# A change to a kernel

A Trainium2 kernel in Tile. Each change is traced through the code before it is run; then its result is given, and at the end why.

## The inputs

From the reference program:

~~~python
D_MODEL = 1024
BATCH = 1
SEQ = 1024
DEPTH = 2
CHUNK = 64
Q_BLOCK = 128
N_MIXERS = 2
N_A_LAYERS = (DEPTH + 1) // 2
N_B_LAYERS = DEPTH // 2
FOX_HEADS = 16
FOX_HEAD_DIM = D_MODEL // FOX_HEADS
GLA_HEADS = 4
GLA_DK = D_MODEL // 2
GLA_DV = D_MODEL
GLA_HK = GLA_DK // GLA_HEADS
GLA_HV = GLA_DV // GLA_HEADS
GLA_RANK = 16
GLA_TAU = 16.0
FFN_HIDDEN = int(math.ceil(8 * D_MODEL / 3 / 256) * 256)
N_MOD = 6
EPS = 1e-6
kernel_name = "fox_gla_adaln_hybrid_trunk"
_drawn_inputs = setup_inputs
def setup_inputs(seed: int = 0) -> dict:
    key = jax.random.key(seed)
    ks = jax.random.split(key, 20)
    f32 = jnp.float32
    def nrm(k, shape, fan_in, mult=1.0):
        return jax.random.normal(k, shape, f32) * (mult * fan_in ** -0.5)
    D = D_MODEL
    fox_cols = 3 * D + FOX_HEADS
    gla_cols = 2 * GLA_DK + 2 * GLA_DV + GLA_RANK
    return {
        "x": jax.random.normal(ks[0], (BATCH, SEQ, D), f32),
        "c": jax.random.normal(ks[1], (BATCH, D), f32),
        "ada_w": nrm(ks[2], (DEPTH, D, N_MOD * D), D, 0.5),
        "ada_b": 0.01 * jax.random.normal(ks[3], (DEPTH, N_MOD * D), f32),
        "norm1_g": 1.0 + 0.02 * jax.random.normal(ks[4], (DEPTH, D), f32),
        "norm2_g": 1.0 + 0.02 * jax.random.normal(ks[5], (DEPTH, D), f32),
        "ffn_w_in": nrm(ks[6], (DEPTH, D, 2 * FFN_HIDDEN), D),
        "ffn_w_out": nrm(ks[7], (DEPTH, FFN_HIDDEN, D), FFN_HIDDEN),
        "fox_w_in": nrm(ks[8], (N_A_LAYERS, D, fox_cols), D),
        "fox_b_f": jax.random.uniform(ks[9], (N_A_LAYERS, FOX_HEADS), f32, 1.0, 4.0),
        "fox_w_out": nrm(ks[10], (N_A_LAYERS, D, D), D),
        "gla_w_in": nrm(ks[11], (N_B_LAYERS, D, gla_cols), D),
        "gla_w_a2": nrm(ks[12], (N_B_LAYERS, GLA_RANK, GLA_DK), GLA_RANK),
        "gla_b_a": 0.1 * jax.random.normal(ks[13], (N_B_LAYERS, GLA_DK), f32),
        "gla_g_o": 1.0 + 0.02 * jax.random.normal(ks[14], (N_B_LAYERS, GLA_DV), f32),
        "gla_w_out": nrm(ks[15], (N_B_LAYERS, GLA_DV, D), GLA_DV),
        "final_g": 1.0 + 0.02 * jax.random.normal(ks[16], (D,), f32),
    }
def setup_inputs(seed=0):
    import zlib
    import numpy as np
    out = dict(_drawn_inputs(seed))
    spreads = {}
    factors = {'ada_b': 3.433,
     'norm1_g': 6.463,
     'norm2_g': 6.647,
     'gla_b_a': 5.56,
     'gla_g_o': 8.0,
     'final_g': 2.865}
    for name, (base, spread) in spreads.items():
        noise = np.random.default_rng([zlib.crc32(name.encode()), seed]).standard_normal(out[name].shape)
        drawn = base * np.exp(spread * noise) if base else spread * noise
        out[name] = __import__('jax').numpy.asarray(drawn.astype(out[name].dtype))
    for name, factor in factors.items():
        out[name] = (out[name] * factor).astype(out[name].dtype)
    return out
~~~

## The kernel

This version passes the check below. Parts that the changes do not touch are left out, as marked.

~~~python
from collections import deque
from contextlib import ExitStack, contextmanager
import concourse.bass as bass
import concourse.tile as tile
from concourse import mybir
from concourse._compat import with_exitstack
from concourse.masks import make_identity
F32 = mybir.dt.float32
FR = mybir.dt.float32r
BF16 = mybir.dt.bfloat16
I32 = mybir.dt.int32
AF = mybir.ActivationFunctionType
ALU = mybir.AluOpType
P = 128
S = 1024
D = 1024
ND = D // P
HALF = 512
# ... lines 19 to 25 left out
class Ring:
# ... lines 27 to 30 left out
    def __call__(self, shape, dtype, name):
# ... lines 32 to 34 left out
        return self.pool.tile(shape, dtype, tag=s, name=f"{name}_{s}_{self.n}")
class Pair:
    def __init__(self, hi, lo):
        self.hi, self.lo = hi, lo
@with_exitstack
def trunk(ctx, tc, x, c, ada_w, ada_b, norm1_g, norm2_g, ffn_w_in, ffn_w_out,
# ... lines 41 to 46 left out
    big = ctx.enter_context(tc.tile_pool(name="big", bufs=1))
    psp = ctx.enter_context(tc.tile_pool(name="psp", bufs=1, space=bass.MemoryType.PSUM))
# ... lines 49 to 57 left out
    class Cycle:
        def __init__(self, v):
            self.v, self.i = v, -1
        def __call__(self, *_):
            self.i += 1
            return self.v[self.i % len(self.v)]
    class Views:
        def __init__(self, slots, n, shape, nm, dtype=F32):
            self.v = []
            for s in slots:
                t = big.tile([P, n] + shape, dtype, tag=s, name=f"{nm}_{s}")
                self.v += [t[:, i] for i in range(n)]
            self.i = 0
        def __call__(self, *_):
            r = self.v[self.i % len(self.v)]
            self.i += 1
            return r
    def hsl(hf):
        if hf < 2:
            return slice(hf * HALF, (hf + 1) * HALF)
        return slice(hf * 256, (hf + 1) * 256)
# ... lines 79 to 82 left out
    def run(g):
        for _ in g:
            pass
# ... lines 86 to 96 left out
    def weave(a, ta, b, tb, lags=None):
        ca = cb = 0.0
        a_on = b_on = True
        bb = nc.cur_bb.bb.instructions
        hist = {e: [] for e in lags or ()}
        while a_on or b_on:
            n = len(bb)
            if a_on and (not b_on or ca * tb <= cb * ta):
                r = next(a, None)
                a_on = r is not None
                ca += r or 0.0
                for e, h in hist.items():
                    new = [i for i in bb[n:] if i.engine == ENG[e]]
                    h.append(new[-1] if new else h[-1] if h else None)
            else:
                r = next(b, None)
                b_on = r is not None
                cb += r or 0.0
                for e, h in hist.items():
                    if len(h) > lags[e] and h[-1 - lags[e]] is not None:
                        for i in bb[n:]:
                            if i.engine == ENG[e]:
                                tc.add_manual_dep(i, h[-1 - lags[e]].name, mybir.DependencyInfo(
                                    mybir.DependencyClass.NoSync, mybir.DependencyReason.DATA), reason="order")
# ... lines 121 to 134 left out
    def split(hi, lo, src):
        nc.scalar.copy(hi, src)
        nc.vector.tensor_sub(lo, src, hi.bitcast(F32))
# ... lines 138 to 142 left out
    def enter_ffn():
        sl = list(ws.q)
        opr_["r"], opr_["sg"], opr_["keep"] = Ring(big, sl[:6]), sl[6:], False
        ex = Views(ex_sl, 2, [HALF], "ex").v
# ... lines 147 to 150 left out
        opr_["x"] = Views(list(wr.q), 2, [HALF], "xv").v
# ... lines 152 to 159 left out
    def load_w(src, name, ws=ws, later=False):
# ... lines 161 to 166 left out
        hi, lo, rw = flat(w.hi), flat(w.lo), flat(raw)
# ... lines 168 to 170 left out
        def parts(his=(0, 1), los=(0, 1, 2, 3)):
            for i in his:
                cs = slice(i * n // 2, (i + 1) * n // 2)
                with behind("A"):
                    nc.scalar.copy(hi[:, cs], rw[:, cs])
            for i in los:
                cs = slice(i * n // 4, (i + 1) * n // 4)
                with behind("G" if i < 3 else "D"):
                    (nc.gpsimd if i < 3 else nc.vector).tensor_sub(lo[:, cs], rw[:, cs], hi[:, cs].bitcast(F32))
# ... lines 180 to 209 left out
    def sum16(out, t, ps):
        nc.scalar.copy(t, ps[32:48, :])
        nc.vector.tensor_add(out, ps[0:16, :], t)
    class Weights:
        def __init__(self, loads):
            self.loads = deque(loads)
            self.got = deque()
            self.depth = 3
        def next(self):
            while self.loads and len(self.got) < self.depth:
                f, *a = self.loads.popleft()
                self.got.append(f(*a))
            return self.got.popleft()
    def mm3(ps, ah, al, bh, bl, start, stop):
        nc.tensor.matmul(ps, ah, bh, start=start, stop=False)
        nc.tensor.matmul(ps, ah, bl, start=False, stop=False)
        nc.tensor.matmul(ps, al, bh, start=False, stop=stop)
    def proj(ps, w, hs, hf):
        cs = hsl(hf)
        for k in range(8):
            mm3(ps, w.hi[:, k, :], w.lo[:, k, :], hs[k].hi[:, cs], hs[k].lo[:, cs], k == 0, k == 7)
            yield 0.65
    def proj_tok(ps, w2, hs, t):
        ts_ = psl(t)
        for k in range(8):
            w = w2[k // 4]
            mm3(ps, hs[k].hi[:, ts_], hs[k].lo[:, ts_], w.hi[:, k % 4, :], w.lo[:, k % 4, :], k == 0, k == 7)
# ... lines 237 to 241 left out
    take = lambda n: [fr.popleft() for _ in range(n)]
    xr = Ring(big, take(8))
    adr_sl = take(6)
    sqv = Views(take(1), 2, [D], "sq", BF16).v
# ... lines 246 to 250 left out
    yv = Views(mrows[2:], 2, [HALF], "y0")
    mrows = Views(mrows[:1], 8, [P], "mrows").v
    wst = Ring(big, take(5))
    acc2 = Views(take(1), 2, [2, 256], "acc2")
# ... lines 255 to 325 left out
    def last_of(e):
        return next(i for i in reversed(nc.cur_bb.bb.instructions) if i.engine == ENG[e])
# ... lines 328 to 332 left out
    def ada_end(l, j, acc):
        mp = pj([P, 2, 4], F32, f"mp{l}{j}")
# ... lines 335 to 359 left out
    def ada_steps(l, j, acc, raw_of, nt, ahead):
# ... lines 361 to 368 left out
        for _ in range(ahead):
# ... lines 370 to 390 left out
    class Pace:
# ... lines 392 to 394 left out
        def __call__(self, t):
            self.at += t
            while self.q and self.at >= 0:
                w = next(self.q[0], None)
# ... lines 399 to 407 left out
    ada0, ada0p, ada1 = Pace(), Pace(), Pace()
    def ada1_queue(js, acc, raws_):
        r = Cycle(raws_)
        for j in js:
            ada1.q.append(ada_steps(1, j, acc, r, 2, len(raws_) - 1))
# ... lines 413 to 478 left out
    def x_tr(hf, tp, i, vector):
        ps = (xt1r if hf else xt0r)([P, 2, 256], F32, f"xr{hf}{tp}{i}")
# ... lines 481 to 483 left out
        if (hf, i) not in xTs:
            xTs[(hf, i)] = big.tile([P, 2, HALF], F32, tag=(xb_sl if hf else xa_sl)[i], name=f"xT{hf}{i}")
        (nc.vector.tensor_copy if vector else nc.scalar.copy)(
            xTs[(hf, i)][:, :, 256 * tp:256 * tp + 256], ps)
    def x_spill(hf):
        for i in range(4):
            nc.sync.dma_start(xT_d[2 * i:2 * i + 2, :, hsl(hf)].rearrange("a p t -> p a t"), xTs[(hf, i)])
# ... lines 491 to 502 left out
    def rb_copy():
        t = big.tile([P, HALF], F32, tag=rb_sl, name="rbs")
        nc.scalar.copy(t, rbs[0])
        rbs.append(t)
    def h_mul(d):
        y = xps[d] = yv()
        nc.vector.tensor_mul(y, xTs[(1, d // 2)][:, d % 2], rbs[-1])
    def h_mod(d, hf, vector=True):
        hi = hT[d].hi[:, hsl(hf)]
        src = xps.pop(d)
        y = ys_[(d, hf)] = src if hf else yv()
        for o in (hi, y):
# ... lines 515 to 518 left out
    def h_lo(d, hf):
        hi, lo = hT[d].hi[:, hsl(hf)], hT[d].lo[:, hsl(hf)]
        nc.vector.tensor_sub(lo, ys_.pop((d, hf)), hi.bitcast(F32))
    def last_ins():
        return nc.cur_bb.bb.instructions[-1]
    def first_acc(hf):
        return [(w, bank(3 * hf + i, [P, HALF], f"{nm}s{hf}"))
                for i, (nm, w) in enumerate((("f", wf), ("q", wq0), ("k", wk0)))]
    def first_k(d, hf, acc, parts=(0, 1)):
        hi, lo = hT[d].hi[:, hsl(hf)], hT[d].lo[:, hsl(hf)]
        (_, f), (wq, q), (wk, k) = acc
        if 0 in parts:
            nc.tensor.matmul(f, wf[:, d, :], hi, start=d == 0, stop=False)
            for w, ps in ((wq, q), (wk, k)):
                nc.tensor.matmul(ps, w.hi[:, d, :], hi, start=d == 0, stop=False)
                nc.tensor.matmul(ps, w.lo[:, d, :], hi, start=False, stop=False)
        if 1 in parts:
            nc.tensor.matmul(f, wf[:, d, :], lo, start=False, stop=d == 7)
            for w, ps in ((wq, q), (wk, k)):
                nc.tensor.matmul(ps, w.hi[:, d, :], lo, start=False, stop=d == 7)
# ... lines 539 to 542 left out
    SPM, RBM = (3, 4)
# ... lines 544 to 559 left out
    def norm_half(xs, ss, hs, l, hf, psr, tmp, rest=None):
        rb = rms_rows(ss, f"{l}0{hf}", psr)
        gates = [(SPM, sp_ins[-1]), (RBM, last_ins())]
        cs = hsl(hf)
        def parts(k, y):
            hi, lo = hs[k].hi[:, cs], hs[k].lo[:, cs]
            if k % 2 == 0:
                nc.scalar.activation(hi, y, AF.Identity, bias=mcol(l, 0, k))
                nc.vector.scalar_tensor_tensor(lo, y, mcol(l, 0, k), hi.bitcast(F32),
                                               op0=ALU.add, op1=ALU.subtract)
            else:
                nc.scalar.activation(y, y, AF.Identity, scale=acol(l, 0, k), bias=mcol(l, 0, k))
                nc.scalar.copy(hi, y)
                nc.gpsimd.tensor_sub(lo, y, hi.bitcast(F32))
# ... lines 574 to 583 left out
        return gates
# ... lines 585 to 619 left out
    sr, tr, orr, pj = ps_rings(2, 3, 1, 2)
# ... lines 621 to 624 left out
    def qk_tiles(p):
# ... lines 626 to 633 left out
        return {nm: big.tile([P, S], FR, tag=sl, name=f"{nm}{p}") for nm, sl in at.items()}
    def q_evac(ps, t, hf):
        cs = hsl(hf)
# ... lines 637 to 643 left out
    def k_evac(ps, t, hf):
        cs = hsl(hf)
# ... lines 646 to 648 left out
        nc.scalar.copy(KA[0:64, cs], ps[0:64, :])
        nc.scalar.copy(KB[64:128, cs], ps[64:128, :])
        nc.scalar.copy(KA[64:128, cs], ps[0:64, :])
        nc.scalar.copy(KB[0:64, cs], ps[64:128, :])
        nc.vector.tensor_sub(KLA[0:64, cs], ps[0:64, :], KA[0:64, cs].bitcast(F32))
        nc.vector.tensor_sub(KLB[64:128, cs], ps[64:128, :], KB[64:128, cs].bitcast(F32))
    def w_loads(wmat, lo, w=P):
        return [(load_w, wmat[:, lo:lo + w], f"w{lo}_")]
    def v_loads(wmat, lo):
        return [(load_w, wmat[psl(k0, 4), lo:lo + 256], f"wv{lo}_{k0}") for k0 in (0, 4)]
    def out_loads(wmat, k0, kc):
        mw = 1024 // kc
        return [(load_w, wmat[psl(k0, kc), m0:m0 + mw], f"wo{k0}_{m0}") for m0 in range(0, D, mw)]
# ... lines 662 to 670 left out
    def depth(gr):
        return 4 if gr[0] < 2 else OD
    def op_raw(l, gr, abs_, ring=0):
        if not opr_:
            enter_ffn()
        n = depth(gr)
        if gr[0] < 0:
            w, cols, k0 = Wg, gr[1:], 0
        else:
            c0 = (gr[0] * FH if gr[0] < 2 else 0) + gr[1] * 2 * P
            cols = (c0, c0 + P)
            k0 = 0 if gr[0] < 2 else 2 * OD * (gr[0] - 2)
            w = (ffn_w_in if gr[0] < 2 else ffn_w_out)[l]
        for ab in abs_:
            r = raw_view(ring)[:, 0:n * P].rearrange("p (k m) -> p k m", k=n)
            c1 = cols[ab[0]]
            if gr[0] < 2:
# ... lines 688 to 691 left out
            raws.setdefault(gr, {})[ab] = r
    def op_block(l, gr, ab, *after):
        t = op_tile([depth(gr), P], f"o{l}{gr[0]}{gr[1]}{ab[0]}{ab[-1]}")
        split(t[:, 0], t[:, 1], raws[gr][ab])
# ... lines 696 to 698 left out
    def op_sums(l, gr, *after):
        r = raws[gr]
        a11, a21, a22 = r[A11], r[A21], r[A22]
        n = depth(gr)
# ... lines 703 to 707 left out
        t = op_tile([n, P], f"o{l}{gr[0]}{gr[1]}s")
# ... lines 709 to 712 left out
    def make_s4(gr):
        r = raws[gr]
        nc.gpsimd.tensor_sub(r[A12], r[A12], r[A11])
    def op_s2(l, gr):
        w = op_block(l, gr, A11)
        r = raws[gr]
        nc.gpsimd.tensor_sub(r["s"], r[A11], r[A12])
        return w
    def op_a12(l, gr):
        w = op_block(l, gr, A12)
        make_s4(gr)
        return w
    def op_out(l, k0, kc, m0, i):
# ... lines 726 to 729 left out
        nc.scalar.copy(t[:, 0], raw)
        (nc.gpsimd if i == 2 else nc.vector).tensor_sub(t[:, 1], raw, t[:, 0].bitcast(F32))
        return as_pair(t)
    def op_aw():
        raw = raw_view(0)[:, 0:P].rearrange("p (k m) -> p k m", k=8)
        nc.sync.dma_start(raw, Wg[:, 3072:3088].rearrange("(k p) m -> p k m", p=P))
# ... lines 736 to 739 left out
    def op_v(kind, k):
        def raw(kk, r):
            v = raw_view(0)
            nc.sync.dma_start(v, Wg[psl(kk), 1024 + r * HALF:1024 + (r + 1) * HALF])
# ... lines 744 to 761 left out
        nc.scalar.copy(t[:, 0], y)
# ... lines 763 to 765 left out
    def op_first(l, gr, ab, *loads):
        for a in loads:
            op_raw(l, *a)
        return op_block(l, gr, ab)
    A11, A12, A21, A22 = (0, 0), (0, 1), (1, 0), (1, 1)
    def ffn_loads(l):
        blk = lambda gr, ab, *after: (op_block, l, gr, ab, *after)
        sums = lambda gr, *after: (op_sums, l, gr, *after)
        outs = lambda k0, kc, n: [(op_out, l, k0, kc, m0, i) for i in range(n) for m0 in range(0, D, 512 // kc)]
        g, u = GROUPS[:2]
        four = (A11, A21, A22, A12)
        r = [(op_first, l, g, A11, (g, four), (u, (A11, A12))), blk(g, A12), blk(g, A21), blk(g, A22, (u, (A21, A22)))]
        gs = GROUPS[1:] + OGROUPS
        for a, n in zip(gs, gs[1:] + [None]):
            first, then = ((n, four[:2]),), ((n, four[2:]),)
            if n is None:
                first = then = ()
            if a == u:
                r += [blk(a, A11), blk(a, A12, *first), blk(a, A21), blk(a, A22, *then)]
                continue
            r += [blk(a, A11), sums(a, *first)]
            if a[0] < 2:
                r += [blk(a, A11), (op_a12, l, a), blk(a, A21, *then), blk(a, A22), blk(a, A12)]
            else:
# ... lines 790 to 796 stand in the diff
        r = [(op_aw,)] + [(op_v, kind, k) for kind in VKINDS for k in range(4)]
        for a, n in zip(MGROUPS, MGROUPS[1:] + [None]):
            first, then = ((n, four[:2]),), ((n, four[2:]),)
            if n is None:
                first = then = ()
            r += [(op_first, 1, a, A11, (a, four)) if a is MGROUPS[0] else blk(a, A11)]
            r += [(op_sums, 1, a, *first), blk(a, A11), (op_a12, 1, a), blk(a, A21, *then), blk(a, A22), blk(a, A12)]
        return r
    Wg = gla_w_in[0]
    loads = []
    for p in range(7):
        loads += w_loads(W, (p + 1) * P)
        if p < 6:
            loads += v_loads(W, 2 * D + (p // 2 + 1) * 256)
        loads += w_loads(W, D + (p + 1) * P)
    loads += out_loads(fox_w_out[0], 0, 4) + 2 * out_loads(fox_w_out[0], 4, 4)
# ... lines 813 to 819 stand in the diff
    zt = lpr([16, S], F32, "zt")
    ze = lpr([16, S], F32, "ze")
    cum = lpr([16, S], F32, "cum")
    qkt = {0: qk_tiles(0)}
    vts = {}
    wvs = {}
    def first_z(hf, acc):
        cs = hsl(hf)
        f = zt[:, cs]
        sum16(f, ze[:, cs], acc[0][1])
        nc.scalar.activation(ze[:, cs], f, AF.Abs, bias=bf)
        nc.vector.tensor_scalar(zt[:, cs], f, bf, 0.0, op0=ALU.add, op1=ALU.min)
        if hf:
            nc.scalar.activation(ze, ze, AF.Exp, scale=-1.0)
    def gates_end():
        nc.scalar.activation(ze, ze, AF.Ln, bias=1.0)
        nc.vector.tensor_sub(zt, zt, ze)
        nc.vector.tensor_tensor_scan(cum, zt, zt, 0.0, ALU.add, ALU.bypass)
        nc.sync.dma_start(cum_d, cum)
        load_cum(0)
        load_cum(1)
    def v_split(g, tp, ps):
# ... lines 842 to 879 left out
    wv0 = [load_w(W[psl(k0, 4), 2 * D:2 * D + 256], f"wv{k0}_", wvr, True) for k0 in (0, 4)]
    wvs[0] = [w for w, _ in wv0]
# ... lines 882 to 927 left out
    for n, (d, hf) in enumerate(rest0):
# ... lines 929 to 956 left out
    feed.depth = 1
# ... lines 958 to 961 left out
    def v_half(g, half, then=None):
        if g not in vts:
            vts[g] = []
        if g not in wvs:
            wvs[g] = [feed.next(), feed.next()]
        for tp in range(2 * half, 2 * half + 2):
            ps = pj([P, 2, 256], F32, f"vps{g}{tp}")
            for i in range(2):
                yield from proj_tok(ps[:, i, :], wvs[g], hT, 2 * tp + i)
# ... lines 971 to 975 left out
    def qk_proj(p, i):
        if i == 0:
            qkt[p] = qk_tiles(p)
        wt = feed.next()
        feed.depth = 3
        for hf in range(2):
            ps = pj([P, HALF], F32, f"qk{i}{p}{hf}")
            yield from proj(ps, wt, hT, hf)
# ... lines 984 to 987 left out
    def scores(u):
# ... lines 989 to 998 left out
        for qi in range(2):
# ... lines 1000 to 1002 left out
            for n_, (k0, k1) in enumerate(zip(cuts, cuts[1:])):
# ... lines 1004 to 1020 left out
    def outputs(u, lps):
# ... lines 1022 to 1061 left out
        nc.scalar.copy(ot, ops[64:128, :])
# ... lines 1063 to 1066 left out
    def finish(u, lps):
# ... lines 1068 to 1070 left out
        yield from outputs(u, lps)
        if (a, g) == (1, ORDER[-1]) and (p < 7 or "oT" in dbg):
            nc.sync.dma_start(oT_d[p], oTs[p])
    def attention(p):
        for a in range(2):
            for g in ORDER:
                u = (p, a, g)
                lps = yield from scores(u)
                if p:
                    ada0p(0.8)
                if pending[0] is not None:
                    yield from finish(*pending[0])
                pending[0] = (u, lps)
        if p == 7:
            yield from finish(*pending[0])
    def chain(*gs):
        for g in gs:
            yield from g
# ... lines 1089 to 1093 left out
    run(v_half(0, 0, gates_end))
    q_evac(accs[1][1][1], qkt[0], 1)
    k_evac(accs[1][2][1], qkt[0], 1)
    run(v_half(0, 1, lambda: split_after.update((e, last_of(e)) for e in "ADG")))
    in_order(begin)
    v_last = last_of("D")
    for p in range(7):
# ... lines 1101 to 1103 left out
        weave(attention(p), 23.0, chain(*parts), 31.0 if p < 6 else 20.8, LAGS)
# ... lines 1105 to 1118 left out
    def reload_h(src_d, hs, k, nm):
        raw = wr([P, S], F32, f"{nm}{k}")
        nc.sync.dma_start(raw, src_d[k])
        split(hs[k].hi, hs[k].lo, raw)
    def out_chunk(k0, kc, hs, xs, l, j, nm, halves, after=None, before=None, mt=2, behind=None):
        for m in range(8):
            if before is not None:
                yield from before(m)
            if m % mt == 0:
                wt = feed.next()
            ms = psl(m % mt)
            for hf in halves:
                cs = hsl(hf)
                ps = pj([P, width(hf)], F32, f"{nm}{k0}{m}{hf}p")
                for k in range(kc):
                    with ExitStack() as es:
# ... lines 1135 to 1137 left out
                        mm3(ps, wt.hi[:, k, ms], wt.lo[:, k, ms], hs[k0 + k].hi[:, cs], hs[k0 + k].lo[:, cs],
# ... lines 1139 to 1144 left out
    def last_chunk(k0, kc, hs, xs, l, j, nm, v, norm, mt=2, each=None, meanwhile=None, psr=None):
        behind = None
        for hf in (0, 2, 3) if each else (0, 1):
            sq = SumSq(v, hf, (0 if each else LATE1) if hf else 8)
            def after(m, h_, sq=sq):
                sq(m, xs[m][:, hsl(h_)])
# ... lines 1151 to 1156 left out
            run(out_chunk(k0, kc, hs, xs, l, j, f"{nm}{hf}", (hf,), after,
# ... lines 1158 to 1163 left out
    def fox_tail():
# ... lines 1165 to 1173 left out
        yield from out_chunk(0, 4, oh, xs, 0, 2, "fo", (0, 1), before=ahead)
    weave(attention(7), 27.0, fox_tail(), 36.0, LAGS)
    split(oh[7].hi, oh[7].lo, oTs[7])
# ... lines 1177 to 1181 left out
    def ffn_slots(sl):
        assert len(sl) == 19
        ex_sl[:] = sl[16:]
        return {"to": sl[0:4], "b": sl[4:12], "hid": sl[12:16]}
# ... lines 1186 to 1188 left out
    def ffn(l, oh, xs, slots, nm, mid, norm_end, each=None):
        nonlocal pj, pin
        pj, psr = ps_rings(6, 2)
        b = {}
        def block(name, sl):
            b[name] = [big.tile([P, 2, HALF], FR, tag=sl[k], name=f"{name}{l}{k}") for k in range(4)]
        hi = lambda t: t[:, 0]
        lo = lambda t: t[:, 1]
        sv = Views(slots["to"], 2, [HALF], f"ss{l}").v
        block("B11", slots["b"][0:4])
        block("B21", slots["b"][4:8])
        yav = Views(slots["hid"], 2, [HALF], f"ya{l}")
        ya = [yav() for _ in range(8)]
# ... lines 1202 to 1205 left out
        def normed(y, k, hf, rb):
            nc.vector.scalar_tensor_tensor(y, xs[k][:, hsl(hf)], acol(l, 1, k), rb, op0=ALU.mult, op1=ALU.mult)
        def split_t(t, y, shift=None):
            if shift is None:
                nc.scalar.copy(hi(t), y)
                nc.vector.tensor_sub(lo(t), y, hi(t).bitcast(F32))
            else:
                nc.scalar.activation(hi(t), y, AF.Identity, bias=shift)
                nc.vector.scalar_tensor_tensor(lo(t), y, shift, hi(t).bitcast(F32), op0=ALU.add, op1=ALU.subtract)
        def norm(hf, ss):
# ... lines 1216 to 1219 left out
            gates = [(SPM, sp_ins[-1]), (RBM, last_ins())]
# ... lines 1221 to 1223 left out
            return gates
# ... lines 1225 to 1233 left out
        yv_ = Views(slots["to"], 2, [HALF], f"yb{l}").v
# ... lines 1235 to 1252 left out
        def gate_view(i, key):
            if i % 2:
                return xs[key[0]][:, hsl(key[1])]
            if key[0] not in sgt:
                sgt[key[0]] = Views(sg[key[0]:key[0] + 1], 2, [HALF], f"sg{l}{key[0]}").v
# ... lines 1258 to 1261 left out
        for i in range(NPR):
            for nm_ in ("B11", "B12", "B21", "B22", "T1", "T2", "T3", "T4"):
# ... lines 1264 to 1266 left out
                hid_d[(nm_, i)] = tc.dram_tile([P, HALF] if raw_ else [P, 2, HALF], F32,
                                               name=f"hid{l}_{nm_}{i}")
# ... lines 1269 to 1316 left out
        def prod(w, t):
            ps = pin([P, HALF], F32, f"p{l}")
            n = len(t)
            for k in range(n):
                mm3(ps, w.hi[:, k, :], w.lo[:, k, :], hi(t[k]), lo(t[k]), k == 0, k == n - 1)
            tick()
            ada1(0.64 * n)
            return ps
        def add(G, key, ps, src=None):
# ... lines 1326 to 1329 left out
        pin = Ring(psp, list(pj.q) + list(psr.q))
        gs = [Group(*g) for g in GROUPS]
        second_half()
        wgs = [[[None, None], [None, None]] for _ in range(2)]
        def plain_tile(kind, m, hf, after=()):
            wg = wgs[kind]
            ps = pin([P, HALF], F32, f"p{l}")
            for k in range(8):
                if wg[m][k // 4] is None:
                    wg[m][k // 4] = feed.next()
                    feed.depth = 1
                w = wg[m][k // 4]
                t = (b["B12"] + B22)[k] if hf else (B11 + B21)[k]
                with ExitStack() as es:
# ... lines 1344 to 1346 left out
                    mm3(ps, w.hi[:, k % 4, :], w.lo[:, k % 4, :], hi(t), lo(t), k == 0, k == 7)
# ... lines 1348 to 1356 left out
        for kind, m, hf in ((0, 0, 1), (0, 1, 1), (1, 0, 1), (1, 1, 1), (1, 1, 0)):
# ... lines 1358 to 1370 left out
        pin, pj = Ring(psp, bk[:5]), Ring(psp, bk[5:])
        feed.depth = 5
# ... lines 1373 to 1376 left out
        early_raw = Cycle([xs[k][:, hsl(hf)] for k in (6, 7) for hf in range(2)])
        late_raw = Cycle(list(tmpv) + [opr_["u"][0]])
        o = [{} for _ in range(OC)]
        ONAMES = ("B11", "T1", "T2", "T3", "B21", "T4", "B22")
        FIRST = (3, 4, 5, 6, 0, 1, 2, 11, 12, 13, 14, 7, 8, 9, 10, 15, 16, 17, 18, 19, 20)
        def part(c_):
# ... lines 1383 to 1393 left out
            for j, n in enumerate(order):
# ... lines 1395 to 1406 left out
        def last_part():
            sl = slots["hid"] + slots["b"][4:8]
            for i in range(4):
                m = NFH - 4 + i
                h = hp[m] = Pair(big.tile([P, S], FR, tag=sl[2 * i], name=f"hh{l}{m}"),
                                 big.tile([P, S], FR, tag=sl[2 * i + 1], name=f"hl{l}{m}"))
                for hf in range(2):
                    cs, src = hsl(hf), hid_d[(BN[(m % 2, hf)], m // 2)]
                    nc.sync.dma_start(h.hi[:, cs].bitcast(F32), src[:, 0])
                    nc.sync.dma_start(h.lo[:, cs].bitcast(F32), src[:, 1])
                    yield
        def load_xr(i):
            for a in range(2):
                for hf in range(2):
                    xr[(a, hf)] = late_raw()
                    nc.sync.dma_start(xr[(a, hf)], x_sp[2 * i + a][:, hsl(hf)])
        nxt, n_nxt = [None], [0]
        def advance(n):
            while n_nxt[0] < n:
                next(nxt[0], None)
                n_nxt[0] += 1
        for X in gs[2:]:
            up = lambda n: advance(n) if X is gs[-1] else None
            if X is gs[-2]:
                ada1.flush()
                nxt[0] = part(0)
                advance(4)
            nc.scalar.copy(dest(X, C11), prod(feed.next(), B11))
            p5 = prod(feed.next(), T1)
            up(8)
            add(X, C12, prod(feed.next(), T2), C11)
            up(11)
            add(X, C11, prod(feed.next(), B21))
            fin(X, C11)
            add(X, C22, prod(feed.next(), T3), C12)
            add(X, C12, p5)
            up(15)
            add(X, C21, prod(feed.next(), T4), C22)
# ... lines 1445 to 1448 left out
            add(X, C12, prod(feed.next(), B22))
            fin(X, C12)
            up(21)
        bk = list(pin.q) + list(pj.q)
        pin, pj = Ring(psp, bk[:7]), Ring(psp, bk[7:])
        for i in range(4):
            zs[i] = big.tile([P, 2, HALF], F32, tag=slots["to"][i], name=f"z{l}{i}")
        for c_ in range(OC):
# ... lines 1457 to 1459 left out
            for i in range(4):
                Y1, Y3 = (xs[2 * i][:, hsl(hf)] for hf in range(2))
                Y2, Y4 = (xs[2 * i + 1][:, hsl(hf)] for hf in range(2))
                Z1, Z5 = zs[i][:, 0], zs[i][:, 1]
                if last and i == 3:
                    feed.depth = 3
                def p_(j):
                    ps = prod(feed.next(), o[c_][ONAMES[j]])
# ... lines 1468 to 1478 left out
                def onto(y, ps, first=True):
                    if c_ == 0 and first:
                        nc.scalar.copy(y, ps)
# ... lines 1482 to 1509 left out
        ada1.flush()
        bk = sorted(bk)
        n = 4 if each else 2
        pin, pj = Ring(psp, bk[3:3 + n]), Ring(psp, bk[:3] + bk[3 + n:])
        def meanwhile():
            for _ in range(2):
# ... lines 1516 to 1518 left out
        sv = Views(slots["b"][0:4], 2, [HALF], f"se{l}").v
        tmp = Views(slots["to"], 2, [HALF], f"te{l}")
# ... lines 1521 to 1523 left out
    slots = ffn_slots(rest)
    norm_banks = Ring(psp, ["b3", "b4"])
    B = {}
    ys1, ss1 = {}, []
    def blocks_half(hf, rb, tmp):
        cs = hsl(hf)
        for r, n0 in ((0, "B1"), (1, "B2")):
            nm = f"{n0}{hf + 1}"
            o = {"B11": 0, "B21": 4, "B12": 8, "B22": 12}[nm]
            B[nm] = [big.tile([P, 2, HALF], FR, tag=H_SL[o + k], name=f"m{nm}{k}") for k in range(4)]
# ... lines 1534 to 1540 left out
    def split_block(t, y, shift=None, pool=False):
        if shift is None:
            nc.scalar.copy(t[:, 0], y)
# ... lines 1544 to 1547 left out
    def split_half(hf):
        for k in range(8):
            t = B[f"B{1 + k // 4}{hf + 1}"][k % 4]
            split_block(t, ys1[(hf, k)], None if k % 2 else mcol(1, 0, k), pool=hf == 0)
    def norm_mixer(hf, ss, tmp):
# ... lines 1553 to 1556 left out
        gates = [(SPM, sp_ins[-1]), (RBM, last_ins())]
        blocks_half(0, rb, tmp)
        split_half(0)
        return gates
    def mid(*js):
        v = Views(slots["hid"], 2, [HALF], f"ad{js[0]}").v
# ... lines 1563 to 1568 left out
    gs_d = tc.dram_tile([8, P, S], F32, name="gs_d")
# ... lines 1570 to 1574 left out
    yb = Views(slots["b"][0:4], 2, [HALF], "yb1")
# ... lines 1576 to 1583 left out
    def block(nm, sl):
        B[nm] = [big.tile([P, 2, HALF], FR, tag=sl[k], name=f"m{nm}{k}") for k in range(4)]
# ... lines 1586 to 1590 left out
    for k in range(4):
        nc.gpsimd.tensor_sub(y11[k], y12[k], y11[k])
        split_block(B["T1"][k], y11[k])
        nc.vector.tensor_sub(y11[k], y22[k], y11[k])
        split_block(B["T2"][k], y11[k], even(k, mcol(1, 0, k + 4)))
    split_half(1)
    for k in range(4):
        nc.sync.dma_start(b12_d[k], B["B12"][k].bitcast(F32))
    aw = feed.next()
    feed.depth = 5
    aT = big.tile([P, S], FR, tag=sg[1], name="aT")
    nc.gpsimd.memset(aT.bitcast(F32), 0.0)
    def a_half(hf):
        ps = bk8([P, HALF], F32, f"aps{hf}")
        cs = hsl(hf)
        for k in range(8):
            t = B[f"B{1 + k // 4}{hf + 1}"][k % 4]
# ... lines 1608 to 1611 left out
        nc.scalar.copy(aT[0:16, cs], a)
        nc.vector.tensor_sub(aT[32:48, cs], a, aT[0:16, cs].bitcast(F32))
    xsl = list(x_slots)
    C = {}
    def c_block(nm, sl):
        v = Views(sl, 2, [HALF], f"vc{nm}").v
        C[nm] = v
    def v_prod(nm):
        t = B[nm]
        ps = [bk8([P, HALF], F32, f"vp{nm}{i}") for i in range(4)]
        for k in range(4):
            w = feed.next()
            for i in range(4):
                mm3(ps[i], t[k][:, 0, psl(i)], t[k][:, 1, psl(i)], w.hi, w.lo, k == 0, k == 3)
# ... lines 1626 to 1636 left out
    c_block("12", xsl[0:2])
    for t, ps in enumerate(v_prod("B11")):
        nc.scalar.copy(C["12"][t], ps)
    c_block("11", xsl[2:4])
    for t, ps in enumerate(v_prod("B21")):
# ... lines 1642 to 1644 left out
    for k in range(4):
        nc.vector.tensor_sub(y12[k], y22[k], y12[k])
        split_block(B["T3"][k], y12[k], even(k, ds[:, k:k + 1]))
    v_out("11", Ring(big, xsl[6:8]))
    for t, ps in enumerate(v_prod("T2")):
        nc.vector.tensor_add(C["12"][t], C["12"][t], ps)
    block("T4", slots["b"][0:4])
    for k in range(4):
        nc.vector.tensor_sub(y21[k], y21[k], y11[k])
        split_block(B["T4"][k], y21[k])
    c_block("22", xsl[4:6])
    for t, ps in enumerate(v_prod("T3")):
# ... lines 1657 to 1664 left out
    for t, ps in enumerate(v_prod("B22")):
        nc.vector.tensor_add(C["12"][t], C["12"][t], ps)
    c_block("21", xsl[6:8])
    stg = Ring(big, xsl[2:4])
    for t, ps in enumerate(v_prod("T4")):
        nc.vector.tensor_add(C["21"][t], C["22"][t], ps)
    v_out("21", stg)
    for t, ps in enumerate(v_prod("T1")):
# ... lines 1673 to 1676 left out
    ada_v = Views(slots["to"][0:2], 2, [HALF], "ad").v
# ... lines 1678 to 1683 left out
    pin, pj = Ring(psp, bk[:5]), Ring(psp, bk[5:])
    gr_ = Ring(big, slots["to"][2:4] + xsl[0:2])
    def gates(h):
        b16, t2 = gr_([P, S], F32, f"b16_{h}"), gr_([P, S], F32, f"t2_{h}")
        for hf in range(2):
            cs = hsl(hf)
            ps = pj([P, HALF], F32, f"z{h}{hf}")
            nc.tensor.matmul(ps, w2t[:, 0, psl(h)], aT[:, cs], start=True, stop=False)
            nc.tensor.matmul(ps, w2t[:, 1, psl(h)], aT[:, cs], start=False, stop=True)
            nc.scalar.activation(t2[:, cs], ps, AF.Abs, bias=bacol(h))
            nc.vector.tensor_scalar(b16[:, cs], ps, bacol(h), 0.0, op0=ALU.add, op1=ALU.min)
        yield
        nc.scalar.activation(t2, t2, AF.Exp, scale=-1.0)
        nc.scalar.activation(t2, t2, AF.Ln, bias=1.0)
        nc.vector.tensor_sub(t2, b16, t2)
        for hf in range(2):
            cs = hsl(hf)
            nc.vector.tensor_tensor_scan(b16[:, cs], rm, t2[:, cs], 0.0, ALU.mult, ALU.add)
        b3 = b16.rearrange("p (n c) -> p n c", c=P)
        cols = sm.tile([P, 3, NB], F32, tag="dec", name=f"dec{h}")
        mid_, nmid, last = (cols[:, i] for i in range(3))
        nc.vector.tensor_scalar(mid_, b3[:, :, CH - 1], 1.0 / 16, None, op0=ALU.mult)
        nc.vector.tensor_scalar(nmid, b3[:, :, CH - 1], -1.0 / 16, None, op0=ALU.mult)
        nc.vector.tensor_scalar(last, b3[:, :, P - 1], 1.0 / 16, None, op0=ALU.mult)
        nc.scalar.activation(decs[:, h], last, AF.Exp)
        yield
        ek, eq = gr_([P, S], F32, f"ek{h}"), gr_([P, S], F32, f"eq{h}")
        for i, (t, sc, bias) in enumerate(((ek, -1.0 / 16, mid_), (t2, -1.0 / 16, last), (eq, 1.0 / 16, nmid))):
            for n in range(NB):
                nc.scalar.activation(t[:, psl(n)], b16[:, psl(n)], AF.Exp, scale=sc, bias=bias[:, n:n + 1])
                if n == 3:
                    yield
            nc.scalar.dma_start(fac_d[h, i], t)
        nc.scalar.activation(b16, b16, AF.Exp, scale=1.0 / 16)
        nc.scalar.dma_start(fac_d[h, 3], b16)
        yield
    pool_m = (slots["b"][4:8] + slots["hid"] + xsl[2:4] + xsl[6:8] + ex_sl + xsl[4:6] + slots["b"][0:4] + slots["to"][2:4] + xsl[0:2]
              + sg + slots["to"][0:2])
    assert len(pool_m) == 29
    mq = deque(pool_m)
    mtake = lambda n: [mq.popleft() for _ in range(n)]
    opnd = Ring(big, mtake(9))
    order_m = {}
    dsts = [Views(sl, 2, [HALF], f"gd{n}").v for n, sl in enumerate((xsl[6:8], xsl[4:6], xsl[2:4], xsl[6:8], xsl[4:6]))]
    def products(X, d, fin):
        def prod(t):
            ps = pin([P, HALF], F32, "gp")
            w = feed.next()
            for k in range(4):
                mm3(ps, w.hi[:, k, :], w.lo[:, k, :], t[k][:, 0], t[k][:, 1], k == 0, k == 3)
            ada1(2.56)
            return ps
        add = lambda o, ps, src=None: nc.vector.tensor_add(d[o], d[o if src is None else src], ps)
        nc.scalar.copy(d[0], prod(B["B11"]))
        p5 = prod(B["T1"])
        yield
        add(1, prod(B["T2"]), 0)
        yield
        add(0, prod(B["B21"]))
        fin(0)
        yield
        add(3, prod(B["T3"]), 1)
        add(1, p5)
        yield
        add(2, prod(B["T4"]), 3)
        fin(2)
        add(3, p5)
        fin(3)
        yield
# ... lines 1753 to 1765 stand in the diff
    yv = Views(mtake(1), 2, [HALF], "gy")
    vr = Ring(big, mtake(4))
    kdr_ = Ring(big, mtake(2))
    gsv = Views(mtake(2), 2, [HALF], "gs")
    s_slot, on_slot, atz_slot, ahl_slot = mtake(4)
    ad_sl = mtake(2)
    assert not mq
    atz = Views([atz_slot], 2, [4, P], "atz")
    athl = Ring(big, [ahl_slot])
    fr_ = {}
    def front(h, i, hf, src, loaded=None):
        fs = loaded or load_fac(h, i, hf)
        if i == 0:
            y, kd = yv(), kdraw()
            nc.vector.tensor_mul(y, src, fs[0])
            nc.vector.tensor_mul(kd, src, fs[1])
            t = opnd([P, 2, HALF], FR, f"kin{h}{hf}")
            split(t[:, 0], t[:, 1], y)
            fr_[("kd", h, hf)], fr_[("k", h, hf)] = kd, t
            return
        for nm, f in zip(("qb", "qs"), fs):
            y = yv()
            nc.vector.scalar_tensor_tensor(y, src, QS, f, op0=ALU.mult, op1=ALU.mult)
            t = opnd([P, 2, HALF], FR, f"{nm}{h}{hf}")
            split(t[:, 0], t[:, 1], y)
            fr_[(nm, h, hf)] = t
    def load_fac(h, i, hf):
        fs = [facv(), facv()]
# ... lines 1794 to 1800 stand in the diff
        nc.sync.dma_start(B["B12"][k].bitcast(F32), b12_d[k])
    bk = list(pin.q) + list(pj.q)
    bk.sort()
    pj, atr, kvr, opr, trr = (Ring(psp, x) for x in (bk[:3], bk[3:4], bk[4:5], bk[5:7], bk[7:8]))
    for v_ in atz.v:
        nc.gpsimd.memset(v_, 0.0)
    S_t = big.tile([P, 2, 2, 256], FR, tag=s_slot, name="S_t")
    on_t = big.tile([P, 2, 2, 256], F32, tag=on_slot, name="on_t")
    ada_v = Views(ad_sl, 2, [HALF], "ad2").v
    ada1_queue((3, 4), ada_v[0][:, 0:256], ada_v[1:4])
    ADA_A, ADA_B = 2.2, 1.0
    def front_gen(h):
        wt = [None, None]
        for hf in range(2):
            for i in range(2):
                fs = load_fac(h, i, hf)
                if wt[i] is None:
                    wt[i] = feed.next()
                ps = pj([P, HALF], F32, f"gf{h}{i}{hf}")
                for k in range(8):
                    t = B[f"B{1 + k // 4}{hf + 1}"][k % 4]
                    mm3(ps, wt[i].hi[:, k, :], wt[i].lo[:, k, :], t[:, 0], t[:, 1], k == 0, k == 7)
                    yield 0.65
# ... lines 1824 to 1829 stand in the diff
            t = vr([P, 2, 2, 256], FR, f"gvt{h}{tp}")
            nc.sync.dma_start(t.bitcast(F32), v_d[h, tp])
            r.append(t)
        return r
    def load_gs(h):
        r = {}
        for g in range(2):
            for dv in range(2):
                r[(dv, g)] = gsv()
                nc.sync.dma_start(r[(dv, g)], gs_d[2 * h + dv][:, hsl(g)])
                nc.scalar.activation(r[(dv, g)], r[(dv, g)], AF.Silu)
        return r
    def head_back(h, vt, gs):
        dec = decs[:, h]
        kd = {}
        S_, I_ = slice(0, 2), lambda t, i: (t[:, 0, psl(i)], t[:, 1, psl(i)])
        def kd_trans(g):
            tp = trr([P, 4, P], F32, f"kdt{h}{g}")
            for i in range(4):
                nc.tensor.transpose(tp[:, i, :], fr_[("kd", h, g)][:, psl(i)], ident)
            kd[g] = kdr_([P, 2, 4, P], FR, f"kd{h}{g}")
            split(kd[g][:, 0], kd[g][:, 1], tp)
        def intra(g):
            ap = atr([P, 4, P], F32, f"at{h}{g}")
            for i in range(4):
                mm3(ap[:, i, :], *I_(fr_[("k", h, g)], i), *I_(fr_[("qb", h, g)], i), True, True)
# ... lines 1856 to 1861 left out
        def state(n):
            kv = kvr([P, 256], F32, f"kv{h}{n}")
            v = vt[n // 2]
            mm3(kv, kd[n // 4][:, 0, n % 4, :], kd[n // 4][:, 1, n % 4, :], v[:, 0, n % 2, :], v[:, 1, n % 2, :],
# ... lines 1866 to 1875 left out
        def og_out(g):
            for dv in range(2):
# ... lines 1878 to 1883 left out
                if h < 3 or "og" in dbg:
                    nc.sync.dma_start(og_d[2 * h + dv][:, hsl(g)], d)
# ... lines 1886 to 1889 left out
        for g in range(2):
# ... lines 1891 to 1896 left out
            for half in range(2):
                o = opr([P, 2, 256], F32, f"go{h}{g}{half}")
                sst = sm.tile([P, 2], F32, tag="gss", name=f"gss{h}{g}{half}")
                for i2 in range(2):
                    i = 2 * half + i2
                    pr = 4 * g + i
                    v = vt[pr // 2]
                    oo = o[:, i2, :]
                    mm3(oo, ahl[:, 0, i], ahl[:, 1, i], v[:, 0, pr % 2, :], v[:, 1, pr % 2, :], True, pr == 0)
                    yield 0.35
                    if pr:
                        mm3(oo, *I_(fr_[("qs", h, g)], i), sp[pr][:, 0], sp[pr][:, 1], False, True)
                        yield 0.35
                    if pr + 2 < NB:
                        sp[pr + 2] = state(pr + 1)
                        yield 0.35
                    junk = sm.tile([P, 256], BF16, tag="junk", name=f"junk{h}{pr}")
                    nc.scalar.activation(junk, oo, AF.Square, accum_out=sst[:, i2:i2 + 1])
                nc.vector.tensor_scalar(sst, sst, 1.0 / 256, EPS, op0=ALU.mult, op1=ALU.add)
                nc.gpsimd.tensor_tensor(sst, sst, mhalf[:, 0:2], op=ALU.pow)
                for i2 in range(2):
                    nc.vector.tensor_scalar(on_t[:, half, i2], o[:, i2, :], sst[:, i2:i2 + 1], None, op0=ALU.mult)
                yield 0.01
# ... lines 1920 to 1929 stand in the diff
        for k in range(4):
            reload_h(og_d, oh, k, "gr")
            for k_ in (2 * k, 2 * k + 1):
                nc.sync.dma_start(xs[k_], x_d[k_])
        for k in (4, 5):
            reload_h(og_d, oh, k, "gr")
# ... lines 1936 to 1941 stand in the diff
            cs = hsl(g)
            split(oh[6 + dv].hi[:, cs], oh[6 + dv].lo[:, cs], gs3[(dv, g)])
    ada1.flush()
    dump_d("og", og_d)
    rest = [s_ for s_ in pool_m if s_ not in x_slots and s_ not in sg]
    late_sl = [s_ for s_ in rest if s_ in list(vr.q) + list(kdr_.q) + [s_slot, on_slot, atz_slot, ahl_slot]
               + pool_m[0:9] + pool_m[21:23]]
    rest = [s_ for s_ in rest if s_ not in late_sl] + late_sl
    slots = ffn_slots(rest)
    fin_sl = Ring(big, H_SL[0:8])
    fz = {}
    def final_scale(m, hf):
        z = fzv()[:, 0:width(hf)]
        nc.scalar.mul(z, xs[m][:, hsl(hf)], fgcol(m))
        fz[(m, hf)] = z
    def final_norm(hf, ss, tmp):
        n = width(hf) // P
        rs = rms_cols(ss, f"f{hf}", pin, n)
        ring = Ring(psp, list(pin.q) + list(pj.q)) if hf == 3 else pin
        for i in range(n):
            t = hsl(hf).start // P + i
            ob = fin_sl([P, D], F32, f"ob{t}")
            for q in range(2):
# ... lines 1965 to 1967 left out
                cs = hsl(q)
# ... lines 1969 to 1974 left out
    def fzv():
        if not fzs:
            fzs.append(Views(H_SL[8:16], 2, [HALF], "fz"))
# ... lines 1978 to 1985 left out
def kernel(**inputs):
# ... lines 1987 to 1989 left out
    from concourse import mybir as _mybir
    from concourse.bass_utils import run_bass_kernel_spmd as _run
# ... lines 1992 to 1997 left out
    for i, (shape, dtype) in enumerate(_OUTS):
# ... lines 1999 to 2005 left out
~~~

## The check

Each version is built for the chip and then run in the instruction-level simulator with its race detector on. The run must end, and the outputs must be finite and agree with the reference within bounds. A version can fail by a data race, a semaphore race, a deadlock, NaN or inf, wrong values, a read of memory that it has not written, or a refusal by the build. The simulator fills memory that was never written with NaN and refuses most reads of bytes that still belong to an earlier tile. Tile gives a tile its slot at its first write; tiles of one tag take their slots in the order in which the code first writes them, while other ready work may be reordered; a deadlock over slots is found when the kernel is built. The race detector takes semaphore waits and drains, with what follows from them, as order. Queue order serves between TensorE's matmuls and transposes, except in the row-tile case below; on another engine it does not order a compute instruction's write after an earlier compute instruction's read, whatever the distance. It also counts as data races, when nothing orders them, two engines on one PSUM bank and 32-partition quadrant, reads included; two matmuls from different row tiles of one tiling mode into one bank and quadrant; and two Pool instructions in which different Q7 cores both read or both write the same 16 partitions, the cores being counted from each operand's start partition. A wait on an engine's compute instruction covers its earlier compute instructions. Most reads of SBUF or PSUM bytes last written under another tensor's name are refused, padding included.

## Change 1, to the kernel above

~~~diff
--- before.py
+++ after.py
@@ -790,7 +790,7 @@
                 r += [(op_s2, l, a), blk(a, A21, *then), blk(a, A12), blk(a, A22), blk(a, "s")]
         return r + outs(NFH - 4, 4, 2 + l)
     VKINDS = ("A11", "A12", "S2", "S3", "S4", "A22", "S1")
-    MGROUPS = [(-1, 2048 + 2 * h * P, 2048 + (2 * h + 1) * P) for h in range(4)] + [(-1, 512, 0)]
+    MGROUPS = [(-1, 2048 + 2 * h * P, 2048 + (2 * h + 1) * P) for h in range(2)] + [(-1, 512, 0)]
     def mixer_loads():
         blk = lambda gr, ab, *after: (op_block, 1, gr, ab, *after)
         four = (A11, A21, A22, A12)
@@ -813,7 +813,8 @@
     loads += ffn_loads(0)
     loads += mixer_loads()
     for h in range(1, 4):
-        loads += w_loads(Wg, 512 + h * P) + w_loads(Wg, h * P)
+        loads += w_loads(Wg, 512 + h * P) + w_loads(Wg, h * P) + w_loads(Wg, 2560 + (h - 1) * P)
+    loads += w_loads(Wg, 2560 + 3 * P)
     loads += out_loads(gla_w_out[0], 0, 4) + 2 * out_loads(gla_w_out[0], 4, 4)
     loads += ffn_loads(1)
     feed = Weights(loads)
@@ -1753,13 +1754,19 @@
         add(1, prod(B["B22"]), 1)
         fin(1)
         yield
-    for h in range(4):
-        g = gates(h)
+    def all_gates():
+        for h in range(4):
+            yield from gates(h)
+    g = all_gates()
+    for h in range(2):
         def r_fin(o, d=dsts[h], h=h):
             nc.sync.dma_start(gs_d[2 * h + o // 2][:, hsl(o % 2)], d[o])
         for _ in products(MGROUPS[h], dsts[h], r_fin):
             next(g, None)
-        run(g)
+            next(g, None)
+            next(g, None)
+            next(g, None)
+    run(g)
     ada1.flush()
     facv = Views(mtake(4), 2, [HALF], "fac")
     kdraw = Views(mtake(1), 2, [HALF], "kdr")
@@ -1794,7 +1801,7 @@
         for n, f in enumerate(fs):
             nc.sync.dma_start(f, fac_d[h, 2 * i + n][:, hsl(hf)])
         return fs
-    for _ in products(MGROUPS[4], dsts[4], lambda o: front(0, o // 2, o % 2, dsts[4][o])):
+    for _ in products(MGROUPS[2], dsts[2], lambda o: front(0, o // 2, o % 2, dsts[2][o])):
         pass
     block("B12", H_SL[8:12])
     for k in range(4):
@@ -1824,6 +1831,22 @@
                 ada1(5.1)
                 front(h, i, hf, ps, fs)
                 yield 0.01
+    def r_gen(j):
+        w = feed.next()
+        for hf in range(2):
+            ps = pj([P, HALF], F32, f"gr{j}{hf}")
+            for k in range(8):
+                t = B[f"B{1 + k // 4}{hf + 1}"][k % 4]
+                mm3(ps, w.hi[:, k, :], w.lo[:, k, :], t[:, 0], t[:, 1], k == 0, k == 7)
+                yield 0.65
+            ada1(5.1)
+            y = yv()
+            nc.scalar.copy(y, ps)
+            nc.sync.dma_start(gs_d[j][:, hsl(hf)], y)
+            yield 0.01
+    def chain(*gens):
+        for g in gens:
+            yield from g
     def load_v(h):
         r = []
         for tp in range(4):
@@ -1920,10 +1943,9 @@
             yield from og_out(g)
     feed.depth = 3
     for h in range(3):
-        weave(head_back(h, load_v(h), load_gs(h)), 13.0, front_gen(h + 1), 20.8)
+        weave(head_back(h, load_v(h), load_gs(h)), 13.0, chain(front_gen(h + 1), r_gen(4 + h)), 31.2)
     ws.q.extend(sg)
     oh = new_h("gh")
-    gs3 = load_gs(3)
     x_slots = [s_ for s_ in pool_m[9:15]] + [s_ for s_ in pool_m[6:8]]
     xs = [big.tile([P, S], F32, tag=x_slots[k], name=f"x1_{k}") for k in range(8)]
     def go_tail():
@@ -1936,6 +1958,8 @@
         for w in out_chunk(0, 4, oh, xs, 1, 2, "go", (0, 1)):
             ada1(w)
             yield w
+    run(r_gen(7))
+    gs3 = load_gs(3)
     weave(head_back(3, load_v(3), gs3), 13.0, go_tail(), 36.0)
     for dv in range(2):
         for g in range(2):
~~~

### Trace

1. Hunks in order.
 - `MGROUPS` shrinks from 5 to 3 groups: two r pairs, and `(-1, 512, 0)` at index 2.
 - `loads` gains four r weights at columns 2560, 2688, 2816 and 2944.
 - Gates become one generator, advanced four times per product yield; `run(g)` moves after the loop.
 - The k/q group of head 0 now uses `dsts[2]` instead of `dsts[4]`.
 - `r_gen` and `chain` are added. They use `pj` banks, `yv`, `gs_d`, the B blocks and `feed`.
 - The weave takes `chain(front_gen(h + 1), r_gen(4 + h))`.
 - `gs3` moves behind `run(r_gen(7))`.

2. Columns and feed order. The r columns start at 2048, so j=4 is 2560, which is `2560 + (h - 1) * P` at h=1; h=3 gives 2816 (j=6), and the extra load gives 2944 (j=7). `front_gen(1)` pops k (512+128) and then q (128) in its first half, and `r_gen(4)` pops the third weight. At h=3 the queue yields k3, q3, r6, and then `run(r_gen(7))` takes r7 before the `out_loads`. The order agrees.

3. `gs_d` rows. The two product groups write rows 0,1 and 2,3 through `gs_d[2 * h + o // 2]`. `r_gen(4)` and `r_gen(5)` run in the weaves h=0 and h=1, and `load_gs(2)` reads 4,5 after them. Rows 6 and 7 are written before the moved `gs3 = load_gs(3)`. Every read row has a writer earlier in the code.

4. Gates. One head yields 1 + 1 + 3 + 1 = 6 times, so four heads yield 24. A product group yields 6 times with four `next` each, which is 24, so all gates are traced in the first group; later `next(g, None)` calls return None. `gr_` has four slots (`to[2:4]`, `xsl[0:2]`) and each head takes four tiles in ring order. `dsts[0]` on `xsl[6:8]` and `dsts[1]` on `xsl[4:6]` do not meet these.

5. Could `r_gen(7)` read B blocks after `oh = new_h("gh")` or use `yv` after `xs` was named? The printed first writes of `oh` and `xs` are the DMAs and reloads inside `go_tail`, traced after `run(r_gen(7))`. A slot changes hands at the first write, so those tiles wait for these reads. The body of `new_h` is left out.

6. Slots around the last product group. `pool_m` by index: 0-3 `b[4:8]`, 4-7 `hid`, 8-9 `xsl[2:4]`, 10-11 `xsl[6:8]`, 12-14 `ex_sl`, 15-16 `xsl[4:6]`, 17-20 `b[0:4]`, 21-22 `to[2:4]`, 23-24 `xsl[0:2]`, 25-26 `sg`, 27-28 `to[0:2]`. Total 29, as the assert says, with two `sg` slots.
 `opnd = Ring(big, mtake(9))` takes 0-8. `facv = Views(mtake(4), ...)` takes 9-12, that is `xsl[3]`, `xsl[6]`, `xsl[7]`, `ex_sl[0]`. `kdraw` has 13, `yv` 14, `vr` 15-18.

7. Does `dsts[2]` meet any of these? `dsts[2]` is `Views(xsl[2:4])`: d[0], d[1] lie on `xsl[2]` (index 8), and d[2], d[3] on `xsl[3]` (index 9). Index 9 is the first `facv` slot, holding `facv` views 0 and 1. The old `dsts[4]` lay on `xsl[4:6]`, indices 15-16, slots of `vr` that are first written by `load_v(0)` after the group. The new choice shares a bufs=1 tag with the factor tile.

8. First writes on tag `xsl[3]` in code order, last group:
 - `nc.scalar.copy(d[0], prod(B["B11"]))` and `add(1, ..., 0)` write `xsl[2]` only.
 - `add(0, prod(B["B21"]))`, then `fin(0)` calls `front(0, 0, 0, dsts[2][0])`. There `load_fac` takes `[facv(), facv()]`, views 0 and 1, and `nc.sync.dma_start(f, fac_d[...])` writes the factor tile on `xsl[3]`. This is its first write.
 - Only afterwards does `add(3, prod(B["T3"]), 1)` first write the `gd2` tile on `xsl[3]`.
 So the factor tile takes the slot, and the `gd2` tile must wait for its release.

9. When is the factor tile released? Release depends on all accessors. Four `front` calls of head 0 use views 0-7; the fifth `load_fac`, in `front_gen(1)`, returns to views 0 and 1, and so do those of heads 2 and 3. The last reader is a `front(3, ...)` multiply.

10. Can those readers run without d[2] and d[3]? Head 0's qb and qs tiles come from `front(0, 1, hf, dsts[2][2])` and `[3]`, which need the blocked tile. `opnd` has nine slots and each head takes six tiles: head 0 has 0-5, head 1 has 6,7,8,0,1,2, head 2 has 3-8, head 3 has 0-5. Head 1's fourth tile needs slot 0, held by head 0's k tile until `intra` multiplies it with head 0's qb. That qb needs d[2], which waits for the factor release, which waits for head 3's fronts. The ring closes on itself. The `pj` banks close it too: they are the banks of `pin` and the old `pj`, whose products must first be added into the blocked d[3].

11. Might scheduling freedom let the `gd2` tile go first? Tiles of one tag are first written in the order of the code, and step 8 fixes that order. If it were reversed, `front(0, 0, 0)` would wait for readers of d[3], but the printed order does not arrive there.

12. Remaining places. `r_gen` reads PSUM on ScalarE only and writes SBUF, which is legal. `ws` rotation: the loads pulled before `ws.q.extend(sg)` grow from 8 to 11, equal modulo the three pairs of a six-slot ring if each load takes two slots (lines left out). The first out-weight pair landing on `sg` is prefetched at the third `go_tail` pop and used after the weave, so it is only a wait.

13. Forecast: the cycle over tag `xsl[3]` exists on every schedule and is met while slots are assigned, before any simulated instruction. The build should report a deadlock over slots.

Verdict before the run: it deadlocks (chance of passing: 3 in 100).

### Result

The version deadlocked.

~~~text
DeadlockException: Deadlock detected!
Tile x1_2_16043 (needed by I-16157, InstDMACopy from kernel.py::1955) is waiting for a slot of tag 's52' of pool 'big' (bufs=1); all of that tag's slots are held by fac_s52_14299.
Tile x1_1_16042 (needed by I-16152, InstDMACopy from kernel.py::1955) is waiting for a slot of tag 's37' of pool 'big' (bufs=1); all of that tag's slots are held by fac_s37_14298.
Tile x1_3_16044 (needed by I-16158, InstDMACopy from kernel.py::1955) is waiting for a slot of tag 's53' of pool 'big' (bufs=1); all of that tag's slots are held by fac_s53_14300.
Tile gvt11_s35_6_15003 (needed by I-15004, InstDMACopy from kernel.py::1854) is waiting for a slot of tag 's35' of pool 'big' (bufs=1); all of that tag's slots are held by gvt01_s35_2_14504.
Tile gd2_s30_13718 (needed by I-14410, InstTensorTensor from kernel.py::1737) is waiting for a slot of tag 's30' of pool 'big' (bufs=1); all of that tag's slots are held by fac_s30_14297.
Tile gp_b3_21_14457 (needed by I-14468, InstMatmult from kernel.py::224) is waiting for a slot of tag 'b3' of pool 'psp' (bufs=1); all of that tag's slots are held by gp_b3_16_14323.
Tile kdt00_b7_1_14518 (needed by I-14519, InstMatmult from kernel.py::1872) is waiting for a slot of tag 'b7' of pool 'psp' (bufs=1); all of that tag's slots are held by gp_b7_19_14387.
Tile gvt10_s42_5_15001 (needed by I-15002, InstDMACopy from kernel.py::1854) is waiting for a slot of tag 's42' of pool 'big' (bufs=1); all of that tag's slots are held by gvt00_s42_1_14502.
Tile gvt12_s36_7_15005 (needed by I-15006, InstDMACopy from kernel.py::1854) is waiting for a slot of tag 's36' of pool 'big' (bufs=1); all of that tag's slots are held by gvt02_s36_3_14506.
Tile gvt13_s38_8_15007 (needed by I-15008, InstDMACopy from kernel.py::1854) is waiting for a slot of tag 's38' of pool 'big' (bufs=1); all of that tag's slots are held by gvt03_s38_4_14508.
[cut]
~~~

## Trying a fix

Steps 7 to 10 found it: `gd2_s30_13718`, needed by I-14410 at line 1737, is the blocked d[3] view's tile, and `fac_s30_14297` holds s30, the tag of `xsl[3]`. The group needs a destination outside `facv`; `xsl[4:6]` is first reused by `load_v(0)`. The message is cut.

~~~diff
--- before.py
+++ after.py
@@ -1726,5 +1726,5 @@
     opnd = Ring(big, mtake(9))
     order_m = {}
-    dsts = [Views(sl, 2, [HALF], f"gd{n}").v for n, sl in enumerate((xsl[6:8], xsl[4:6], xsl[2:4], xsl[6:8], xsl[4:6]))]
+    dsts = [Views(sl, 2, [HALF], f"gd{n}").v for n, sl in enumerate((xsl[6:8], xsl[2:4], xsl[4:6]))]
     def products(X, d, fin):
         def prod(t):
~~~

`gd2` moves to pool indices 15 and 16, whose next tiles come from `load_v(0)`, after the group. `gd1` on `xsl[2:4]` is written and stored before `facv` or `opnd` starts, and `gates` uses neither pair. The weight order, `gs_d` rows and `sg` wait trace cleanly. What remains is a fault the deadlock hid in left-out lines, such as `new_h`, `Ring` or the paced ada steps, so passing is likely. Chance of passing: 85 in 100.

The patched version passed the check.

The run confirms that the group's destination on `xsl[3]` was the fault and that, with it moved, the build, race detector and values hold; the patched version was not run on a chip. The patch cures the fault for the check, by placement alone. It gives up no part of the change, dropping only two view sets that no product group used any more. The forecast rightly left `new_h` and `Ring` open, as their lines are left out.

## Why change 1 failed

The rule, from the stated behaviour of Tile and confirmed by the message: a bufs=1 slot goes to the tile written first in code order and is kept until all its accessors are done. It decides against a short-lived tile when its own result is what the long-lived holder's last readers wait for.

Before the change the group used `dsts[4]` on `xsl[4:6]`, indices 15 and 16, which `vr` first writes after the group. The index protected these lines, and the change gave it up when it moved the group from `dsts[4]` to `dsts[2]` along with the shorter `MGROUPS`.

On a chip. The build stops while the instructions are being ordered, so no program exists and nothing reaches a chip.

The trace in hindsight. The forecast was right, and by the right cause. Steps 7 and 8 decided it, and steps 9 and 10 closed the cycle. The last remark of step 10, on the `pj` banks, is too wide: of the group's products only those of `T1`, `T3`, `T4` and `B22` wait for the blocked tile. The PSUM holders that the cut message shows are on b3 and b7, and the tile waiting for b7 is a `trr` tile, so the printed lines do not show that a `pj` bank is held. The cycle through `opnd` closes without it. Recounted and correct: 29 slots, 24 gate yields against 6 times 4 `next`, eight factor views, six `opnd` tiles per head. Step 12 rests on left-out lines for the `ws` rotation, as does step 5 for `new_h`. The message shows the factor tile as the holder, which settles step 11's doubt about order. The patched version keeps the new gate pacing, `r_gen` and the moved `gs3`, so those doubts close in the simulator.

To carry over. When a change renumbers which entry of a list of slot views a stage uses, look up that entry's tags in every ring or view set live at the same time. Then compare first writes in code order: a long-lived tile written first on a bufs=1 tag blocks a later tile that its own release depends on.
